# A change to a kernel

A Trainium2 kernel in Tile. Each change is traced through the code before it is run; then its result is given, and at the end why.

## The inputs

From the reference program:

~~~python
D_MODEL = 1024
BATCH = 1
SEQ = 256
DEPTH = 2
CHUNK = 64
N_MIXERS = 2
D_FF = 256 * ((8 * D_MODEL // 3 + 255) // 256)
RMS_EPS = 1e-6
L2_EPS = 1e-6
SC_WIDTH = 3
GDN_HEAD_DIM = 128
GDN_K_HEADS = D_MODEL // 128
GDN_V_HEADS = 2 * GDN_K_HEADS
GDN_KEY_DIM = GDN_K_HEADS * GDN_HEAD_DIM
GDN_VAL_DIM = GDN_V_HEADS * GDN_HEAD_DIM
GDN_CONV_WIDTH = 4
GDN_CONV_DIM = 2 * GDN_KEY_DIM + GDN_VAL_DIM
GDN_IN_DIM = GDN_CONV_DIM + GDN_VAL_DIM + 2 * GDN_V_HEADS
N_SC_LAYERS = (DEPTH + 1) // 2
N_GDN_LAYERS = DEPTH // 2
N_NORMS = 6
kernel_name = "hybrid_shortconv_gdn_macaron_trunk"
_drawn_inputs = setup_inputs
def setup_inputs(seed: int = 0) -> dict:
    key = jax.random.key(seed)
    ks = jax.random.split(key, 16)
    f32 = jnp.float32
    d = D_MODEL
    x = jax.random.normal(ks[0], (BATCH, SEQ, d), f32)
    norm_g = 1.0 + 0.02 * jax.random.normal(ks[1], (DEPTH, N_NORMS, d), f32)
    ffn_w_gate_up = jax.random.normal(ks[2], (DEPTH, 2, d, 2 * D_FF), f32) * d ** -0.5
    ffn_w_down = jax.random.normal(ks[3], (DEPTH, 2, D_FF, d), f32) * D_FF ** -0.5
    sc_w_in = jax.random.normal(ks[4], (N_SC_LAYERS, d, 3 * d), f32) * d ** -0.5
    sc_conv_w = jax.random.normal(ks[5], (N_SC_LAYERS, SC_WIDTH, d), f32) * SC_WIDTH ** -0.5
    sc_w_out = jax.random.normal(ks[6], (N_SC_LAYERS, d, d), f32) * d ** -0.5
    gdn_w_in = jax.random.normal(ks[7], (N_GDN_LAYERS, d, GDN_IN_DIM), f32) * d ** -0.5
    gdn_conv_w = jax.random.normal(ks[8], (N_GDN_LAYERS, GDN_CONV_WIDTH, GDN_CONV_DIM), f32) * GDN_CONV_WIDTH ** -0.5
    gdn_a_log = jnp.log(jax.random.uniform(ks[9], (N_GDN_LAYERS, GDN_V_HEADS), f32, 1.0, 16.0))
    gdn_dt_bias = 1.0 + 0.1 * jax.random.normal(ks[10], (N_GDN_LAYERS, GDN_V_HEADS), f32)
    gdn_norm_w = 1.0 + 0.02 * jax.random.normal(ks[11], (N_GDN_LAYERS, GDN_HEAD_DIM), f32)
    gdn_w_out = jax.random.normal(ks[12], (N_GDN_LAYERS, GDN_VAL_DIM, d), f32) * GDN_VAL_DIM ** -0.5
    return {"x": x, "norm_g": norm_g, "ffn_w_gate_up": ffn_w_gate_up, "ffn_w_down": ffn_w_down,
            "sc_w_in": sc_w_in, "sc_conv_w": sc_conv_w, "sc_w_out": sc_w_out,
            "gdn_w_in": gdn_w_in, "gdn_conv_w": gdn_conv_w, "gdn_a_log": gdn_a_log,
            "gdn_dt_bias": gdn_dt_bias, "gdn_norm_w": gdn_norm_w, "gdn_w_out": gdn_w_out}
def setup_inputs(seed=0):
    import zlib
    import numpy as np
    out = dict(_drawn_inputs(seed))
    spreads = {}
    factors = {'gdn_dt_bias': 57.936, 'gdn_norm_w': 25.236, 'gdn_a_log': 8.0}
    for name, (base, spread) in spreads.items():
        noise = np.random.default_rng([zlib.crc32(name.encode()), seed]).standard_normal(out[name].shape)
        drawn = base * np.exp(spread * noise) if base else spread * noise
        out[name] = __import__('jax').numpy.asarray(drawn.astype(out[name].dtype))
    for name, factor in factors.items():
        out[name] = (out[name] * factor).astype(out[name].dtype)
    return out
~~~

## The kernel

This version passes the check below.

~~~python
from contextlib import ExitStack, nullcontext
import concourse.bass as bass
import concourse.tile as tile
from concourse import mybir
from concourse._compat import with_exitstack
F32 = mybir.dt.float32
F32R = mybir.dt.float32r
AF = mybir.ActivationFunctionType
ALU = mybir.AluOpType
PSUM = bass.MemoryType.PSUM
P = 128
T = 256
NT = 2
D = 1024
KD = D // P
DFF = 2816
NSLAB = DFF // 256
NVH = 16
NG = 4
B32 = 32
EPS = 1e-6
LAG = 6
SPLIT = 1024
HEAD = 2
HEAD0 = 1
NW = 8
NRAW = 3
NSMALL = 22
NBIG = 8
NROW = 3
KQ_WAIT = 3
INV_WAIT = 37
V_WAIT = 4
SCAN_WAIT = 2
ORD = "00111222"
GORD = "00012222"
GSPLIT = 1024
TPOS = 1
DEFER = 4
DEFER0 = 0
ZW1 = 3
ZW2 = 2
SC0 = 3
GUACT = 1
@with_exitstack
def trunk_kernel(ctx: ExitStack, tc: tile.TileContext, x, norm_g, w_gu, w_dn, sc_in, sc_cw, sc_out,
                 gdn_h0, gdn_h1, gdn_a0, gdn_a1, gdn_a2, gdn_v, gdn_z, gdn_cw, gdn_al, gdn_dt, gdn_nw, gdn_out, eye, upper, slower, out, stop=None):
    nc = tc.nc
    V, S, G, PE = nc.vector, nc.scalar, nc.gpsimd, nc.tensor
    const = ctx.enter_context(tc.tile_pool(name="const", bufs=1))
    wp = ctx.enter_context(tc.tile_pool(name="wp", bufs=NW))
    rp = ctx.enter_context(tc.tile_pool(name="rp", bufs=NRAW))
    hp = ctx.enter_context(tc.tile_pool(name="hp", bufs=NSMALL))
    bp = ctx.enter_context(tc.tile_pool(name="bp", bufs=NBIG))
    sp = ctx.enter_context(tc.tile_pool(name="sp", bufs=2))
    ps_acc = ctx.enter_context(tc.tile_pool(name="ps_acc", bufs=4, space=PSUM))
    ps = ctx.enter_context(tc.tile_pool(name="ps", bufs=4, space=PSUM))
    h = [const.tile([P, D], F32, name=f"h{t}") for t in range(NT)]
    for r in (slice(0, 512), slice(512, D)):
        nc.sync.dma_start(h[0][:, r], x[0][:, r])
    ident = const.tile([P, P], F32, name="ident")
    tri_u = const.tile([P, P], F32, name="tri_u")
    tri_s = const.tile([P, P], F32, name="tri_s")
    mhalf = const.tile([P, 8], F32, name="mhalf")
    G.memset(mhalf, -0.5)
    phalf = const.tile([P, 4], F32, name="phalf")
    G.memset(phalf, 0.5)
    def gamma_row(layer, j):
        g = row("gamma")
        nc.sync.dma_start(g, norm_g[layer, j].partition_broadcast(P))
        return g
    class Ticker:
        def __init__(self):
            self.now, self.chains = 0, []
        def start(self, gen, delay=0):
            self.chains.append([self.now + delay, gen])
        def tick(self):
            self.now += 1
            for c in list(self.chains):
                if c[0] <= self.now:
                    try:
                        c[0] = self.now + next(c[1])
                    except StopIteration:
                        self.chains.remove(c)
    tk = Ticker()
    def unit(src, split=SPLIT, after=None):
        n = src.shape[-1]
        raw = rp.tile([P, n], F32, name="raw")
        nc.sync.dma_start(raw, src)
        hi = wp.tile([P, n], F32R, name="whi")
        lo = wp.tile([P, n], F32R, name="wlo")
        for c in range(0, n, split):
            r = slice(c, min(n, c + split))
            with tc.issue_after(after[0]) if after else nullcontext():
                S.activation(hi[:, r], raw[:, r], AF.Copy)
            with tc.issue_after(after[1]) if after else nullcontext():
                V.tensor_tensor(lo[:, r], raw[:, r], hi[:, r], ALU.subtract)
        return hi, lo
    def row(name):
        return sp.tile([P, D], F32, name=name, tag="row", bufs=NROW)
    def slab(shape, dtype, name):
        return hp.tile(shape, dtype, name=name, tag="slab")
    def big(shape, dtype, name):
        return bp.tile(shape, dtype, name=name, tag="big")
    marks = {}
    def load_slab(src, split=SPLIT, order=None):
        us = []
        for q in range(src.shape[0]):
            m = marks[0][int(order[q])] if order else None
            us.append(unit(src[q], 512 if h1[0] and q == 0 else split, m))
            if h1[0] and q == 2:
                nc.sync.dma_start(h[1], x[1])
                h1[0] = False
        return us
    h1 = [True]
    def rstd_of(parts, each=None):
        n = len(parts)
        ss = sp.tile([P, 3], F32, name="ss", bufs=4)
        for i, src in enumerate(parts):
            junk = sp.tile([P, 512], mybir.dt.bfloat16, name="junk", bufs=1)
            sq = S.activation(junk[:, 0:src.shape[-1]], src, AF.Square, scale=1.0 / 32.0, accum_out=ss[:, i:i + 1])
            if each is not None:
                each(i)
        if n == 3:
            G.tensor_scalar(ss[:, 1:2], ss[:, 0:1], ss[:, 1:2], None, ALU.add)
        r = sp.tile([P, 1], F32, name="rstd", bufs=4)
        G.tensor_scalar(r, ss[:, n - 1:n], ss[:, n - 2:n - 1], EPS, ALU.add, ALU.add)
        G.tensor_tensor(r, r, mhalf[:, 0:1], ALU.pow)
        return r, sq.ins
    HALVES = (slice(0, 512), slice(512, D))
    def halves(ap):
        return [ap[:, r] for r in HALVES]
    def pre_norm(t, xh, xl, g):
        r, sq = rstd_of(halves(h[t]))
        xs = row("xs")
        for o, i, gi in zip(halves(xs), halves(h[t]), halves(g)):
            st = V.scalar_tensor_tensor(o, i, r, gi, ALU.mult, ALU.mult).ins
        def turn(after=None):
            for b, o in enumerate(halves(xs)):
                pt = ps.tile([P, 4, P], F32, name="mm")
                with tc.issue_after(after) if after else nullcontext():
                    for k in range(4):
                        PE.transpose(pt[:, k, :], o[:, k * P:(k + 1) * P], ident)
                dh = xh[:, t, 4 * b:4 * b + 4, :]
                a = S.activation(dh, pt, AF.Copy).ins
                v = V.tensor_tensor(xl[:, t, 4 * b:4 * b + 4, :], pt, dh, ALU.subtract).ins
            marks[t] = (None, (sq, st), (a, v))
        return turn
    def post_norm(t, acc, g, dst=None):
        u = row("xs")
        def scale(i):
            a, r = acc[i]
            V.tensor_tensor(u[:, r], a, g[:, r], ALU.mult)
        if dst is None:
            scale(1)
            rstd, sq = rstd_of([a for a, _ in acc])
            scale(0)
        else:
            rstd, sq = rstd_of([a for a, _ in acc], scale)
        for r in HALVES:
            st = V.scalar_tensor_tensor(h[t][:, r], u[:, r], rstd, h[t][:, r], ALU.mult, ALU.add).ins
            if dst is not None:
                nc.sync.dma_start(dst[:, r], h[t][:, r])
        return sq, st
    both = []
    def new_xT():
        x2 = sp.tile([P, 2, NT, KD, P], F32R, name="x2", bufs=1)
        both.append(x2)
        return x2[:, 0], x2[:, 1]
    def act_group(pt, w, t, xh, xl, defer=0):
        per = KD // len(w)
        width = w[0][0].shape[-1] // per
        def part(k):
            c = slice((k % per) * width, (k % per + 1) * width)
            return w[k // per][0][:, c], w[k // per][1][:, c]
        for k in range(KD + defer):
            if k < KD:
                hi, lo = part(k)
                PE.matmul(pt, lhsT=xh[:, t, k, :], rhs=hi, start=(k == 0), stop=False)
                PE.matmul(pt, lhsT=xh[:, t, k, :], rhs=lo, start=False, stop=False)
            if k >= defer:
                j = k - defer
                PE.matmul(pt, lhsT=xl[:, t, j, :], rhs=part(j)[0], start=False, stop=(j == KD - 1))
                if j % 2:
                    tk.tick()
    def head_slabs(ws, xh, xl, evac, mid, defer=DEFER):
        late = None
        for t in range(NT):
            if t == 1:
                mid()
            for i, w in enumerate(ws):
                n = w[0][0].shape[-1] * len(w) // KD
                pt = ps.tile([P, n], F32, name="mm")
                act_group(pt, w, t, xh, xl, 0 if i else defer)
                if late is not None:
                    late()
                late = evac(t, i, pt)
        return late
    def stat_group(ptile, w, col, xh, xl):
        per = KD // len(w)
        width = w[0][0].shape[-1] // per
        for k in range(KD):
            c = (k % per) * width + col
            hi = w[k // per][0][:, c:c + P]
            lo = w[k // per][1][:, c:c + P]
            PE.matmul(ptile, lhsT=hi, rhs=xh[:, :, k, :], start=(k == 0), stop=False)
            PE.matmul(ptile, lhsT=hi, rhs=xl[:, :, k, :], start=False, stop=False)
            PE.matmul(ptile, lhsT=lo, rhs=xh[:, :, k, :], start=False, stop=(k == KD - 1))
            if k % 4 == 3:
                tk.tick()
    def wide_group(w, col):
        pt = ps.tile([P, 2, T], F32, name="mm")
        xx = both[-1]
        per = KD // len(w)
        width = w[0][0].shape[-1] // per
        for k in range(KD):
            c = (k % per) * width + col
            hi = w[k // per][0][:, c:c + P]
            lo = w[k // per][1][:, c:c + P]
            PE.matmul(pt, lhsT=hi, rhs=xx[:, :, :, k, :], start=(k == 0), stop=False)
            PE.matmul(pt[:, 1, :], lhsT=lo, rhs=xx[:, 0, :, k, :], start=False, stop=(k == KD - 1))
            if k % 4 == 3:
                tk.tick()
        return pt
    def total(pt, dst):
        c = sp.tile([P, T], F32, name="corr")
        S.activation(c, pt[:, 1, :], AF.Copy)
        V.tensor_tensor(dst, pt[:, 0, :], c, ALU.add)
    def out_proj(srcs, yh, yl, finish, last, lag=LAG):
        n = len(srcs)
        acc = [[(ps_acc.tile([P, 512], F32, name="acc"), r) for r in HALVES] for _ in range(NT)]
        if last:
            b = ps.tile([P, 512], F32, name="mm")
            acc[1][1:] = [(acc[1][1][0][:, 0:256], slice(512, 768)), (b[:, 0:256], slice(768, D))]
        ws = {}
        def step(t, c, parts=None):
            hi, lo = ws[c]
            for o, r in parts or acc[t]:
                PE.matmul(o, lhsT=yh(c, t), rhs=hi[:, r], start=(c == 0), stop=False)
                PE.matmul(o, lhsT=yh(c, t), rhs=lo[:, r], start=False, stop=False)
                i = PE.matmul(o, lhsT=yl(c, t), rhs=hi[:, r], start=False, stop=(c == n - 1)).ins
            tk.tick()
            return i
        turn = None
        for c in range(n + lag):
            if c < n:
                ws[c] = unit(srcs[c])
                step(0, c)
                if c == n - 1:
                    turn = finish(0, acc[0])
            if c >= lag and not (last and c >= n):
                i = step(1, c - lag)
                if c == n + lag - 1 - TPOS and turn:
                    turn(i)
        if last:
            for part in acc[1]:
                for c in range(n - lag, n):
                    step(1, c, [part])
        def mid():
            turn = finish(1, acc[1])
            if turn:
                turn()
        return mid
    def ffn_proj(layer, ab, xh, xl, mid, head=HEAD):
        src = w_gu[layer, ab]
        hh, hl = [None] * NSLAB, [None] * NSLAB
        def alloc(s):
            if s < NBIG:
                b = big([P, 2, 2, T], F32R, "hb")
                hh[s], hl[s] = b[:, 0], b[:, 1]
            else:
                hh[s] = slab([P, 2, T], F32R, "hh")
                hl[s] = slab([P, 2, T], F32R, "hl")
        for s in range(head):
            alloc(s)
        def evac_head(t, s, pt):
            sg = sp.tile([P, 256], F32, name="sg")
            S.activation(sg, pt[:, 0:256], AF.Silu)
            hf = sp.tile([P, 256], F32, name="hf")
            V.tensor_tensor(hf, sg, pt[:, 256:512], ALU.mult)
            def late():
                tp = ps.tile([P, 2, P], F32, name="mm")
                for j in range(2):
                    PE.transpose(tp[:, j, :], hf[:, j * P:(j + 1) * P], ident)
                dh = hh[s][:, :, t * P:(t + 1) * P]
                S.activation(dh, tp, AF.Copy)
                V.tensor_tensor(hl[s][:, :, t * P:(t + 1) * P], tp, dh, ALU.subtract)
            return late
        late = head_slabs([load_slab(src[s], SPLIT, (ORD if layer + ab else "0222")[4 * s:]) for s in range(head)], xh, xl, evac_head, mid,
                          DEFER if layer + ab else DEFER0)
        for s in range(head, NSLAB):
            alloc(s)
            w = load_slab(src[s])
            for j in range(2):
                pg = wide_group(w, j * P)
                pu = wide_group(w, 256 + j * P)
                if late is not None:
                    late()
                    late = None
                sg = sp.tile([P, T], F32, name="sg")
                total(pg, sg)
                S.activation(sg, sg, AF.Silu)
                hf = sp.tile([P, T], F32, name="hf")
                total(pu, hf)
                V.tensor_tensor(hf, sg, hf, ALU.mult)
                S.activation(hh[s][:, j, :], hf, AF.Copy)
                V.tensor_tensor(hl[s][:, j, :], hf, hh[s][:, j, :], ALU.subtract)
        return slab_view(hh), slab_view(hl)
    def slab_view(hs):
        return lambda c, t: hs[c // 2][:, c % 2, t * P:(t + 1) * P]
    def sc_proj(xh, xl, mid):
        hh, hl, cv = [], [], []
        cw = const.tile([P, KD, 3], F32, name="cw")
        nc.sync.dma_start(cw, sc_cw)
        for s in range(4):
            cv.append(slab([P, 2, T], F32, "cv"))
        def evac_head(t, s, pt):
            sg = sp.tile([P, 256], F32, name="sg")
            S.activation(sg, pt[:, 0:256], AF.Copy)
            hf = sp.tile([P, 256], F32, name="hf")
            V.tensor_tensor(hf, sg, pt[:, 256:512], ALU.mult)
            def late():
                tp = ps.tile([P, 2, P], F32, name="mm")
                for j in range(2):
                    PE.transpose(tp[:, j, :], hf[:, j * P:(j + 1) * P], ident)
                S.activation(cv[s][:, :, t * P:(t + 1) * P], tp, AF.Copy)
            return late
        y = []
        late = head_slabs([load_slab(sc_in[s], SPLIT, ORD[4 * s:]) for s in range(HEAD)], xh, xl, evac_head, mid)
        def conv(s):
            yc = slab([P, 2, T], F32, "yc")
            for j in range(2):
                ch = 2 * s + j
                V.tensor_scalar(yc[:, j, :], cv[s][:, j, :], cw[:, ch, 2:3], None, ALU.mult)
                for k in (1, 2):
                    V.scalar_tensor_tensor(yc[:, j, k:], cv[s][:, j, 0:T - k], cw[:, ch, 2 - k:3 - k],
                                           yc[:, j, k:], ALU.mult, ALU.add)
            y.append(yc)
        for s in range(4):
            if s >= HEAD:
                w = load_slab(sc_in[s])
                for j in range(2):
                    pc = wide_group(w, j * P)
                    pv = wide_group(w, 256 + j * P)
                    sg = sp.tile([P, T], F32, name="sg")
                    total(pc, sg)
                    hf = sp.tile([P, T], F32, name="hf")
                    total(pv, hf)
                    V.tensor_tensor(cv[s][:, j, :], sg, hf, ALU.mult)
                    if late is not None:
                        late()
                        late = None
                        for i in range(HEAD):
                            conv(i)
                conv(s)
        for s in range(2):
            w = load_slab(sc_in[4 + s])
            for i in range(2):
                ab = big([P, 2, 2, T], F32R, "hb")
                a, b = ab[:, 0], ab[:, 1]
                hh.append(a)
                hl.append(b)
                hf = sp.tile([P, 2, T], F32, name="yb")
                for j in range(2):
                    total(wide_group(w, (2 * i + j) * P), hf[:, j, :])
                V.tensor_tensor(hf, y[2 * s + i], hf, ALU.mult)
                S.activation(a, hf, AF.Copy)
                V.tensor_tensor(b, hf, a, ALU.subtract)
        return slab_view(hh), slab_view(hl)
    def gdn_proj(xh, xl, mid):
        nc.sync.dma_start(tri_u, upper)
        nc.sync.dma_start(tri_s, slower)
        cw = const.tile([P, 32, 4], F32, name="gcw")
        nc.sync.dma_start(cw, gdn_cw)
        nw = const.tile([P, 1], F32, name="gnw")
        nc.sync.dma_start(nw, gdn_nw)
        al = const.tile([P, NVH], F32, name="al")
        nc.sync.dma_start(al, gdn_al.partition_broadcast(P))
        dtb = const.tile([P, NVH], F32, name="dtb")
        nc.sync.dma_start(dtb, gdn_dt.partition_broadcast(P))
        def small(name, n=2 * NVH):
            return const.tile([P, n], F32, name=name)
        ba = small("ba", 4 * NVH).rearrange("p (t n) -> p t n", t=NT)
        beta = small("beta").rearrange("p (t n) -> p t n", t=NT)
        g = small("glog").rearrange("p (t n) -> p t n", t=NT)
        dec = [[None] * NG for _ in range(NT)]
        etail = small("etail", NVH)
        eg = small("eg", NVH)
        def bc(ap, n):
            return ap.unsqueeze(1).broadcast_to([P, n, ap.shape[-1]])
        def side_bank():
            return (ps if tail[0] else ps_acc).tile([P, 4, P], F32, name="mm" if tail[0] else "acc")
        tail = [False]
        def gates():
            def sm(name):
                return sp.tile([P, NT, NVH], F32, name=name, bufs=1)
            a, u, e, z, q = sm("ga"), sm("gb"), sm("gc"), sm("gd"), sm("ge")
            G.tensor_tensor(a, ba[:, :, NVH:], bc(dtb, NT), ALU.add)
            G.tensor_scalar(u, a, 0.0, -2.0, ALU.max, ALU.mult)
            G.tensor_tensor(e, a, u, ALU.add)
            S.activation(e, e, AF.Exp)
            S.activation(al, al, AF.Exp)
            S.activation(beta, ba[:, :, 0:NVH], AF.Exp, scale=-1.0)
            V.tensor_scalar(z, e, 2.0, None, ALU.add)
            V.reciprocal(z, z)
            V.tensor_tensor(z, z, e, ALU.mult)
            V.tensor_tensor(u, z, z, ALU.mult)
            V.tensor_scalar(q, u, 1.0 / 19.0, None, ALU.mult)
            for k in (17, 15, 13, 11, 9, 7, 5, 3):
                V.scalar_tensor_tensor(q, q, 1.0 / k, u, ALU.add, ALU.mult)
            V.scalar_tensor_tensor(q, q, 1.0, z, ALU.add, ALU.mult)
            V.tensor_scalar(a, a, 0.0, None, ALU.max)
            V.scalar_tensor_tensor(q, q, 2.0, a, ALU.mult, ALU.add)
            V.scalar_tensor_tensor(g, q, -1.0, bc(al, NT), ALU.mult, ALU.mult)
            G.tensor_scalar(beta, beta, 1.0, None, ALU.add)
            V.reciprocal(beta, beta)
            pg = side_bank().rearrange("p a b -> p (a b)")[:, 0:2 * NVH].rearrange("p (t n) -> p t n", t=NT)
            PE.matmul(pg[:, 0, :], lhsT=tri_s, rhs=g[:, 0, :], start=True, stop=True)
            PE.matmul(pg[:, 1, :], lhsT=tri_u, rhs=g[:, 1, :], start=True, stop=True)
            S.activation(etail, pg[:, 0, :], AF.Exp)
            S.activation(eg, pg[:, 1, :], AF.Exp)
        def decays():
            gus = []
            for gi in range(NG):
                gu = big([P, NT, 4, P], F32, "gu")
                for t in range(NT):
                    if 2 * gi + t < GUACT:
                        for hv in range(4):
                            S.activation(gu[:, t, hv, :], tri_u, AF.Copy, scale=g[:, t, 4 * gi + hv:4 * gi + hv + 1])
                        continue
                    V.tensor_tensor(gu[:, t], bc(tri_u, 4),
                                    g[:, t, 4 * gi:4 * gi + 4].unsqueeze(2).broadcast_to([P, 4, P]), ALU.mult)
                gus.append(gu)
            while not convs:
                yield 1
            for gi in range(NG):
                for t in range(NT):
                    pd = side_bank()
                    PE.matmul(pd, lhsT=tri_s, rhs=gus[gi][:, t], start=True, stop=True)
                    d = slab([P, 4, P], F32, "dec")
                    last_exp[0] = S.activation(d, pd, AF.Exp).ins
                    G.affine_select(d, d, pattern=[[0, 4], [1, P]], compare_op=ALU.is_ge, fill=0.0, base=0,
                                    channel_multiplier=-1)
                    dec[t][gi] = d
                if gi % 2:
                    yield 1
            dec_done[0] = True
            while convs:
                kq_silu(*convs.pop(0))
        dec_done, convs = [False], []
        last_exp = [None]
        def silu(o, i):
            with tc.issue_after(last_exp[0]):
                S.activation(o, i, AF.Silu)
        kq = [None] * KD
        kq1 = [None] * KD
        ktok = const.tile([P, KD, P], F32, name="ktok")
        KQ = [[None] * NT for _ in range(NG)]
        Dsc, nk, eq, wt = [None] * NG, [None] * NG, [None] * NG, [None] * NG
        Ld = row("blk").rearrange("p (a b) -> p a b", a=B32)
        def conv(dst, src, ch):
            S.activation(dst, src, AF.Copy, scale=cw[:, ch, 3:4])
            for j in (1, 2, 3):
                V.scalar_tensor_tensor(dst[:, j:], src[:, 0:T - j], cw[:, ch, 3 - j:4 - j],
                                       dst[:, j:], ALU.mult, ALU.add)
        raws, kq_time = {}, [0] * KD
        def kq_raw(kh, c, src):
            if kh not in raws:
                raws[kh] = slab([P, 2, T], F32, "kq")
            conv(raws[kh][:, c, :], src, c * KD + kh)
            if c == 1:
                if dec_done[0]:
                    kq_silu(kh, raws[kh])
                else:
                    convs.append((kh, raws[kh]))
        def kq_silu(kh, t_):
            silu(t_, t_)
            kq[kh], kq_time[kh] = t_, tk.now
        def kq_chain():
            for gi in range(NG):
                ss = sp.tile([P, NT, 2, 2], F32, name="kss", bufs=2)
                k1 = slab([P, 2, 2, P], F32, "kq1")
                pkq = []
                for i in range(2):
                    kh = 2 * gi + i
                    while kq[kh] is None or tk.now < kq_time[kh] + KQ_WAIT:
                        yield 1
                    tp = side_bank().rearrange("p (t c) d -> p t c d", t=NT)
                    for t in range(NT):
                        for c in range(2):
                            PE.transpose(tp[:, t, c, :], kq[kh][:, c, t * P:(t + 1) * P], ident)
                    pk = side_bank().rearrange("p (t c) d -> p t c d", t=NT)
                    for t in range(NT):
                        PE.matmul(pk[:, t, :, :], lhsT=kq[kh][:, 0, t * P:(t + 1) * P],
                                  rhs=kq[kh][:, :, t * P:(t + 1) * P], start=True, stop=True)
                    pkq.append(pk)
                    S.activation(ktok[:, kh, :], tp[:, 0, 0, :], AF.Copy)
                    S.activation(k1[:, i, :, :], kq[kh][:, :, P:], AF.Copy)
                    kq1[kh] = k1[:, i, :, :]
                    for t in range(NT):
                        for c in range(2):
                            junk = sp.tile([P, 512], mybir.dt.bfloat16, name="junk", bufs=1)
                            S.activation(junk[:, 0:P], tp[:, t, c, :], AF.Square, accum_out=ss[:, t, c, i:i + 1])
                    yield 1
                while dec[1][gi] is None:
                    yield 1
                G.tensor_scalar(ss, ss, EPS, None, ALU.add)
                rk = sp.tile([P, NT, 2], F32, name="rk", bufs=2)
                V.reciprocal(rk, ss[:, :, 0, :])
                dd = small(f"dsc{gi}", 8).rearrange("p (t n) -> p t n", t=NT)
                for t in range(NT):
                    G.tensor_tensor(dd[:, t, :].rearrange("p (k v) -> p k v", k=2),
                                    beta[:, t, 4 * gi:4 * gi + 4].rearrange("p (k v) -> p k v", k=2),
                                    rk[:, t, :].unsqueeze(2).broadcast_to([P, 2, 2]), ALU.mult)
                for t in range(NT):
                    m = big([P, 4, 2, P], F32, "KQ")
                    for hv in range(4):
                        V.scalar_tensor_tensor(m[:, hv, :, :], pkq[hv // 2][:, t, :, :], dd[:, t, hv:hv + 1],
                                               bc(dec[t][gi][:, hv, :], 2), ALU.mult, ALU.mult)
                    KQ[gi][t] = m
                    for b in range(4):
                        r = slice(b * B32, (b + 1) * B32)
                        o = Ld[r, :, 8 * gi + t:8 * gi + t + 7:2].rearrange("p i v -> p v i")
                        i_ = m[r, :, 0, b * B32:(b + 1) * B32]
                        S.activation(o, i_, AF.Copy)
                n = small(f"nk{gi}", 4).rearrange("p (t n) -> p t n", t=NT)
                G.tensor_tensor(n, ss[:, :, 0, :], phalf.rearrange("p (t n) -> p t n", t=NT), ALU.pow)
                q = small(f"eq{gi}", 4).rearrange("p (t n) -> p t n", t=NT)
                G.tensor_scalar(q, ss[:, :, 1, :], 128.0 * EPS, None, ALU.mult)
                w = small(f"wt{gi}", 4)
                G.tensor_tensor(w, etail[:, 4 * gi:4 * gi + 4], dd[:, 0, :], ALU.mult)
                Dsc[gi], nk[gi], eq[gi], wt[gi] = dd, n, q, w
                yield 1
            tk.start(invert())
        inv_done = [False] * NG
        def invert():
            LL = row("blk").rearrange("p (a b) -> p a b", a=B32)
            V.transpose(LL, Ld)
            X = row("blk").rearrange("p (a b) -> p a b", a=B32)
            G.memset(X, 0.0)
            G.memset(X.rearrange("p i c -> p (i c)")[:, 0:B32 * B32:B32 + 1], 1.0)
            for j in range(B32 - 1):
                n, m = B32 - 1 - j, j + 1
                tmp = sp.tile([P, 256], F32, name="sg")
                tv = tmp[:, 0:n * m].rearrange("p (i c) -> p i c", i=n)
                V.tensor_tensor(tv, LL[:, j + 1:, j:j + 1].broadcast_to([P, n, m]),
                                X[:, j:j + 1, 0:m].broadcast_to([P, n, m]), ALU.mult)
                V.tensor_tensor(X[:, j + 1:, 0:m], X[:, j + 1:, 0:m], tv, ALU.subtract)
            Xd = row("blk").rearrange("p (a b) -> p a b", a=B32)
            V.transpose(Xd.rearrange("p h c -> p c h"), X.rearrange("p i c -> p c i"))
            Yd = row("blk").rearrange("p (a b) -> p a b", a=B32)
            V.transpose(Yd.rearrange("p h i -> p i h"), X)
            T1 = row("blk").rearrange("p (a b) -> p a b", a=B32)
            for gi in range(NG):
                for t in range(NT):
                    for b in range(4):
                        r = slice(b * B32, (b + 1) * B32)
                        G.tensor_copy(KQ[gi][t][r, :, 0, r], Yd[r, 8 * gi + t:8 * gi + t + 7:2, :])
            yield INV_WAIT
            for half in range(2):
                hs = slice(16 * half, 16 * half + 16)
                gis = (2 * half, 2 * half + 1)
                E = {}
                for gi in gis:
                    E[gi] = slab([P, 8, 64], F32, "E64")
                    for b in range(2):
                        r = slice(b * B32, (b + 1) * B32)
                        G.tensor_copy(E[gi][r, :, r], Xd[r, 8 * gi:8 * gi + 8, :])
                    G.memset(E[gi][0:B32, :, B32:], 0.0)
                pt = side_bank().rearrange("p a (b c) -> p (a b) c", c=B32)
                for x in range(16):
                    ht = 16 * half + x
                    m = KQ[ht // 8][ht % 2]
                    for b in (0, 2):
                        r0, r1 = slice(b * B32, (b + 1) * B32), slice((b + 1) * B32, (b + 2) * B32)
                        PE.matmul(pt[r1, x, :], lhsT=m[r0, (ht // 2) % 4, 0, r1], rhs=Xd[r0, ht, :],
                                  start=True, stop=True)
                for b in (1, 3):
                    r = slice(b * B32, (b + 1) * B32)
                    S.activation(T1[r, hs, :], pt[r], AF.Copy)
                yield 1
                py = side_bank().rearrange("p a (b c) -> p (a b) c", c=B32)
                for x in range(16):
                    ht = 16 * half + x
                    for b in (0, 2):
                        r0, r1 = slice(b * B32, (b + 1) * B32), slice((b + 1) * B32, (b + 2) * B32)
                        PE.matmul(py[r0, x, :], lhsT=T1[r1, ht, :], rhs=Yd[r1, ht, :], start=True, stop=True)
                    PE.matmul(py[B32:64, x, :], lhsT=Yd[B32:64, ht, :], rhs=T1[B32:64, ht, :], start=True, stop=True)
                for gi in gis:
                    x0 = 8 * (gi % 2)
                    S.activation(E[gi][B32:64, :, 0:B32], py[B32:64, x0:x0 + 8, :], AF.Copy, scale=-1.0)
                    for t in range(NT):
                        for b in (0, 2):
                            r0, r1 = slice(b * B32, (b + 1) * B32), slice((b + 1) * B32, (b + 2) * B32)
                            S.activation(KQ[gi][t][r0, :, 0, r1], py[r0, x0 + t:x0 + t + 7:2, :], AF.Copy, scale=-1.0)
                yield 1
                lo, up = slice(0, 64), slice(64, P)
                for gi in gis:
                    pz = side_bank().rearrange("p a (b c) -> p (a b) c", c=64)
                    for x in range(8):
                        PE.matmul(pz[up, x, :], lhsT=KQ[gi][x % 2][lo, x // 2, 0, up], rhs=E[gi][lo, x, :],
                                  start=True, stop=True)
                    S.activation(E[gi][up], pz[up], AF.Copy)
                yield 1
                for gi in gis:
                    pw = side_bank().rearrange("p a (b c) -> p (a b) c", c=64)
                    for x in range(8):
                        PE.matmul(pw[lo, x, :], lhsT=E[gi][up, x, :], rhs=KQ[gi][x % 2][up, x // 2, 0, up],
                                  start=True, stop=True)
                    for t in range(NT):
                        S.activation(KQ[gi][t][lo, :, 0, up], pw[lo, t:t + 7:2, :], AF.Copy, scale=-1.0)
                    inv_done[gi] = True
        nv = [None] * NG
        def v_pair(gi, i, pt, tiles):
            vc = sp.tile([P, 2, T], F32, name="yb")
            for j in range(2):
                conv(vc[:, j, :], pt[:, j, :], 16 + 4 * gi + 2 * i + j)
            silu(vc, vc)
            yield V_WAIT
            tp = ps.tile([P, NT, 2, P], F32, name="mm")
            for t in range(NT):
                for j in range(2):
                    PE.transpose(tp[:, t, j, :], vc[:, j, t * P:(t + 1) * P], ident)
            for t in range(NT):
                S.activation(tiles[t][:, 2 * i:2 * i + 2, :], tp[:, t, :, :], AF.Copy,
                             scale=nk[gi][:, t, i:i + 1])
            if i == 1:
                nv[gi] = tiles
        oS = [[None] * NG for _ in range(NT)]
        osc = [[None] * NG for _ in range(NT)]
        def solve(gi, t, r):
            pu = side_bank()
            for hv in range(4):
                PE.matmul(pu[:, hv, :], lhsT=KQ[gi][t][:, hv, 0, :], rhs=r[:, hv, :], start=True, stop=True)
            y = slab([P, 4, P], F32, "ysol")
            S.activation(y, pu, AF.Copy)
            yield SCAN_WAIT
            return y
        def intra(gi, t, y):
            po = side_bank()
            for hv in range(4):
                PE.matmul(po[:, hv, :], lhsT=KQ[gi][t][:, hv, 1, :], rhs=y[:, hv, :],
                          start=True, stop=True)
            return po
        def out_scale(gi, t, o):
            ss = sp.tile([P, 4], F32, name="oss", bufs=2)
            for hv in range(4):
                junk = sp.tile([P, 512], mybir.dt.bfloat16, name="junk", bufs=1)
                S.activation(junk[:, 0:P], o[:, hv, :], AF.Square, accum_out=ss[:, hv:hv + 1])
            r = small(f"osc{gi}_{t}", 4)
            G.tensor_scalar(ss, ss, 1.0 / 128.0, None, ALU.mult)
            G.tensor_tensor(r.rearrange("p (k v) -> p k v", k=2), ss.rearrange("p (k v) -> p k v", k=2),
                            eq[gi][:, t, :].unsqueeze(2).broadcast_to([P, 2, 2]), ALU.add)
            G.tensor_tensor(r, r, mhalf[:, 0:4], ALU.pow)
            osc[t][gi] = r
            oS[t][gi] = o
        def scan(gi):
            while nv[gi] is None or not inv_done[gi]:
                yield 1
            yield SC0
            y = yield from solve(gi, 0, nv[gi][0])
            yw = row("yw")[:, 0:4 * P].rearrange("p (a b) -> p a b", a=4)
            for hv in range(4):
                V.tensor_scalar(yw[:, hv, :], y[:, hv, :], wt[gi][:, hv:hv + 1], None, ALU.mult)
            po = intra(gi, 0, y)
            o = slab([P, 4, P], F32, "oS")
            S.activation(o, po, AF.Copy)
            yield SCAN_WAIT
            pS = side_bank()
            for i in range(2):
                PE.matmul(pS[:, 2 * i:2 * i + 2, :], lhsT=ktok[:, 2 * gi + i, :], rhs=yw[:, 2 * i:2 * i + 2, :],
                          start=True, stop=True)
            St = row("St")[:, 0:4 * P].rearrange("p (a b) -> p a b", a=4)
            S.activation(St, pS, AF.Copy)
            out_scale(gi, 0, o)
            yield SCAN_WAIT
            pp, pq = side_bank(), side_bank()
            for c, dst in ((0, pp), (1, pq)):
                for i in range(2):
                    PE.matmul(dst[:, 2 * i:2 * i + 2, :], lhsT=kq1[2 * gi + i][:, c, :],
                              rhs=St[:, 2 * i:2 * i + 2, :], start=True, stop=True)
            r = row("rsol")[:, 0:4 * P].rearrange("p (a b) -> p a b", a=4)
            o = slab([P, 4, P], F32, "oS")
            for hv in range(4):
                c = slice(4 * gi + hv, 4 * gi + hv + 1)
                V.scalar_tensor_tensor(r[:, hv, :], pp[:, hv, :], eg[:, c], nv[gi][1][:, hv, :],
                                       ALU.mult, ALU.subtract)
            for hv in range(4):
                c = slice(4 * gi + hv, 4 * gi + hv + 1)
                S.activation(o[:, hv, :], pq[:, hv, :], AF.Copy, scale=eg[:, c])
            yield SCAN_WAIT
            y = yield from solve(gi, 1, r)
            po = intra(gi, 1, y)
            V.tensor_tensor(o, o, po, ALU.subtract)
            out_scale(gi, 1, o)
        hh = [[None] * NG for _ in range(NT)]
        hl = [[None] * NG for _ in range(NT)]
        def z_chain(gi, t, zs):
            while osc[t][gi] is None:
                yield 1
            yield ZW1
            for hv in range(4):
                V.scalar_tensor_tensor(zs[:, hv, :], oS[t][gi][:, hv, :], osc[t][gi][:, hv:hv + 1], zs[:, hv, :],
                                       ALU.mult, ALU.mult)
            yield ZW2
            tp = ps.tile([P, 4, P], F32, name="mm")
            for hv in range(4):
                PE.transpose(tp[:, hv, :], zs[:, hv, :], ident)
            ab = big([P, 2, 4, P], F32R, "hb")
            a, b = ab[:, 0], ab[:, 1]
            S.activation(a, tp, AF.Copy, scale=nw)
            V.scalar_tensor_tensor(b, tp, nw, a, ALU.mult, ALU.subtract)
            hh[t][gi], hl[t][gi] = a, b
        def z_group(gi):
            w = load_slab(gdn_z[gi])
            for t in range(NT):
                pt = ps.tile([P, 512], F32, name="mm")
                act_group(pt, w, t, xh, xl)
                zs = slab([P, 4, P], F32, "zs")
                silu(zs, pt.rearrange("p (h d) -> p h d", h=4))
                tk.start(z_chain(gi, t, zs))
        craw = [slab([P, 2, T], F32, "craw") for _ in range(4)]
        order = [(kh, c) for kh in range(KD) for c in range(2)]
        heads = [order[0:3], order[3:7]]
        def evac_head(t, s, pt):
            n = len(heads[s])
            if s == 0:
                S.activation(ba[:, t, :], pt[:, 0:2 * NVH], AF.Copy)
                pt = pt[:, 2 * NVH:]
                if t == 1:
                    gates()
                    tk.start(decays())
            tok = sp.tile([P, 4, P], F32, name="yb")
            S.activation(tok[:, 0:n, :], pt.rearrange("p (h d) -> p h d", h=n), AF.Copy)
            def late():
                tp = ps.tile([P, 4, P], F32, name="mm")
                for i in range(n):
                    PE.transpose(tp[:, i, :], tok[:, i, :], ident)
                for i, (kh, c) in enumerate(heads[s]):
                    S.activation(craw[kh][:, c, t * P:(t + 1) * P], tp[:, i, :], AF.Copy)
            return late
        def head_tail(late):
            yield 1
            late()
            for kh, c in order[0:7]:
                kq_raw(kh, c, craw[kh][:, c, :])
        tk.start(head_tail(head_slabs([load_slab(gdn_h0, GSPLIT, GORD), load_slab(gdn_h1, GSPLIT, GORD[4:])], xh, xl, evac_head, mid, 0)))
        tk.start(kq_chain())
        pt = None
        for src, tiles in ((gdn_a0, order[7:11]), (gdn_a1, order[11:15]), (gdn_a2, order[15:16])):
            w = load_slab(src)
            for i, (kh, c) in enumerate(tiles):
                if i % 2 == 0:
                    pt = ps.tile([P, 2, T], F32, name="mm")
                stat_group(pt[:, i % 2, :], w, i * P, xh, xl)
                kq_raw(kh, c, pt[:, i % 2, :])
        def v_group(gi):
            w = load_slab(gdn_v[gi])
            tiles = [slab([P, 4, P], F32, "nv") for _ in range(NT)]
            tk.start(scan(gi))
            for i in range(2):
                pt = ps.tile([P, 2, T], F32, name="mm")
                for j in range(2):
                    stat_group(pt[:, j, :], w, (2 * i + j) * P, xh, xl)
                tk.start(v_pair(gi, i, pt, tiles))
        for gi in range(NG - 1):
            z_group(gi)
        for gi in range(NG):
            v_group(gi)
        z_group(NG - 1)
        tail[0] = True
        def view(hs):
            def get(c, t):
                while hs[t][c // 4] is None:
                    tk.tick()
                return hs[t][c // 4][:, c % 4, :]
            return get
        return view(hh), view(hl)
    seq = []
    for layer in range(2):
        seq += [(layer, 0, 'ffn', 0), (layer, 2, 'mix', None), (layer, 4, 'ffn', 1)]
    seq = seq[:stop]
    xT = new_xT()
    g0 = gamma_row(0, 0)
    nc.sync.dma_start(ident, eye)
    pre_norm(0, *xT, g0)()
    mid = lambda xT=xT: pre_norm(1, *xT, g0)()
    for i, (layer, jn, kind, ab) in enumerate(seq):
        last = i == len(seq) - 1
        xh, xl = xT
        if kind == 'ffn':
            hh, hl = ffn_proj(layer, ab, xh, xl, mid, HEAD if i else HEAD0)
            src = [w_dn[layer, ab, c] for c in range(DFF // P)]
        else:
            if layer == 0:
                hh, hl = sc_proj(xh, xl, mid)
                src = [sc_out[c] for c in range(KD)]
            else:
                hh, hl = gdn_proj(xh, xl, mid)
                src = [gdn_out[c] for c in range(NVH)]
        gpost = gamma_row(layer, jn + 1)
        if kind == 'ffn':
            G.tensor_scalar(gpost, gpost, 0.5, None, ALU.mult)
        gpre = None
        if not last:
            gpre = gamma_row(seq[i + 1][0], seq[i + 1][1])
            xT = new_xT()
        def finish(t, acc, last=last, xT=xT, gpost=gpost, gpre=gpre):
            post_norm(t, acc, gpost, out[t] if last else None)
            return None if last else pre_norm(t, *xT, gpre)
        mid = out_proj(src, hh, hl, finish, last)
    mid()
def layout(x, norm_g, ffn_w_gate_up, ffn_w_down, sc_w_in, sc_conv_w, sc_w_out,
           gdn_w_in, gdn_conv_w, gdn_a_log, gdn_dt_bias, gdn_norm_w, gdn_w_out):
    import numpy as np
    def slabs(w, groups, width):
        w = np.asarray(w)
        n = w.shape[1] // (groups * width)
        w = w.reshape(4, 2, P, groups, n, width).transpose(4, 0, 2, 1, 3, 5)
        return np.ascontiguousarray(w.reshape(n, 4, P, 2 * groups * width))
    def cols(parts, n):
        w = np.concatenate(parts, axis=1)
        return c(w.reshape(n, KD // n, P, w.shape[1]).transpose(0, 2, 1, 3).reshape(n, P, -1))
    def c(a):
        return np.ascontiguousarray(a)
    gu = np.asarray(ffn_w_gate_up)
    dn = np.asarray(ffn_w_down)
    sc = np.asarray(sc_w_in)[0]
    gw = np.asarray(gdn_w_in)[0]
    ba = gw[:, 6 * D:]
    kqt = np.stack([gw[:, D:2 * D].reshape(D, KD, P), gw[:, :D].reshape(D, KD, P)], axis=2).reshape(D, 2 * D)
    gcw = np.asarray(gdn_conv_w)[0]
    gcw = np.concatenate([gcw[:, D:2 * D], gcw[:, :D], gcw[:, 2 * D:]], axis=1)
    return {
        "x": c(np.asarray(x).reshape(NT, P, D)),
        "norm_g": c(norm_g),
        "w_gu": c([[slabs(gu[i, j], 2, 256) for j in range(2)] for i in range(2)]),
        "w_dn": c(dn.reshape(2, 2, DFF // P, P, D)),
        "sc_in": c(np.concatenate([slabs(sc[:, D:], 2, 256), slabs(sc[:, :D], 1, 512)])),
        "sc_cw": c(np.asarray(sc_conv_w)[0].reshape(3, KD, P).transpose(2, 1, 0)),
        "sc_out": c(np.asarray(sc_w_out)[0].reshape(KD, P, D)),
        "gdn_h0": cols([ba, kqt[:, 0:3 * P]], 4),
        "gdn_h1": cols([kqt[:, 3 * P:7 * P]], 4),
        "gdn_a0": cols([kqt[:, 7 * P:11 * P]], 4),
        "gdn_a1": cols([kqt[:, 11 * P:15 * P]], 4),
        "gdn_a2": cols([kqt[:, 15 * P:]], 1),
        "gdn_v": slabs(gw[:, 2 * D:4 * D], 1, 512),
        "gdn_z": slabs(gw[:, 4 * D:6 * D], 1, 512),
        "gdn_cw": c(gcw.reshape(4, 32, P).transpose(2, 1, 0)),
        "gdn_al": c(np.asarray(gdn_a_log)[0]),
        "gdn_dt": c(np.asarray(gdn_dt_bias)[0]),
        "gdn_nw": c(np.asarray(gdn_norm_w)[0].reshape(P, 1)),
        "gdn_out": c(np.asarray(gdn_w_out)[0].reshape(NVH, P, D)),
        "eye": np.eye(P, dtype=np.float32),
        "upper": np.triu(np.ones((P, P), np.float32)),
        "slower": np.tril(np.ones((P, P), np.float32), -1),
    }
def kernel(**inputs):
    import concourse.bacc as bacc
    from concourse.bass_utils import run_bass_kernel_spmd
    arrays = layout(**inputs)
    nc = bacc.Bacc("TRN2", target_bir_lowering=False, num_devices=1)
    args = [nc.dram_tensor(f"in_{n}", a.shape, mybir.dt.from_np(a.dtype), kind="ExternalInput").ap()
            for n, a in arrays.items()]
    args.append(nc.dram_tensor("out", (NT, P, D), F32, kind="ExternalOutput").ap())
    with tile.TileContext(nc) as tc:
        trunk_kernel(tc, *args)
    r = run_bass_kernel_spmd(nc, [{f"in_{n}": a for n, a in arrays.items()}], core_ids=[0])
    return r.results[0]["out"].reshape(1, T, D)
~~~

## The check

Each version is built for the chip and then run in the instruction-level simulator with its race detector on. The run must end, and the outputs must be finite and agree with the reference within bounds. A version can fail by a data race, a semaphore race, a deadlock, NaN or inf, wrong values, a read of memory that it has not written, or a refusal by the build. The simulator fills memory that was never written with NaN and refuses most reads of bytes that still belong to an earlier tile. Tile gives a tile its slot at its first write; tiles of one tag take their slots in the order in which the code first writes them, while other ready work may be reordered; a deadlock over slots is found when the kernel is built.

## Change 1, to the kernel above

~~~diff
--- before.py
+++ after.py
@@ -29,7 +29,7 @@
 NBIG = 8
 NROW = 3
 KQ_WAIT = 3
-INV_WAIT = 37
+INV_WAIT = 4
 V_WAIT = 4
 SCAN_WAIT = 2
 ORD = "00111222"
@@ -414,6 +414,7 @@
             V.scalar_tensor_tensor(g, q, -1.0, bc(al, NT), ALU.mult, ALU.mult)
             G.tensor_scalar(beta, beta, 1.0, None, ALU.add)
             V.reciprocal(beta, beta)
+        def gate_sums():
             pg = side_bank().rearrange("p a b -> p (a b)")[:, 0:2 * NVH].rearrange("p (t n) -> p t n", t=NT)
             PE.matmul(pg[:, 0, :], lhsT=tri_s, rhs=g[:, 0, :], start=True, stop=True)
             PE.matmul(pg[:, 1, :], lhsT=tri_u, rhs=g[:, 1, :], start=True, stop=True)
@@ -433,6 +434,7 @@
                 gus.append(gu)
             while not convs:
                 yield 1
+            gate_sums()
             for gi in range(NG):
                 for t in range(NT):
                     pd = side_bank()
@@ -546,6 +548,7 @@
                 V.tensor_tensor(tv, LL[:, j + 1:, j:j + 1].broadcast_to([P, n, m]),
                                 X[:, j:j + 1, 0:m].broadcast_to([P, n, m]), ALU.mult)
                 V.tensor_tensor(X[:, j + 1:, 0:m], X[:, j + 1:, 0:m], tv, ALU.subtract)
+                yield 1
             Xd = row("blk").rearrange("p (a b) -> p a b", a=B32)
             V.transpose(Xd.rearrange("p h c -> p c h"), X.rearrange("p i c -> p c i"))
             Yd = row("blk").rearrange("p (a b) -> p a b", a=B32)
@@ -746,8 +749,8 @@
                 kq_raw(kh, c, craw[kh][:, c, :])
         tk.start(head_tail(head_slabs([load_slab(gdn_h0, GSPLIT, GORD), load_slab(gdn_h1, GSPLIT, GORD[4:])], xh, xl, evac_head, mid, 0)))
         tk.start(kq_chain())
-        pt = None
-        for src, tiles in ((gdn_a0, order[7:11]), (gdn_a1, order[11:15]), (gdn_a2, order[15:16])):
+        for z, (src, tiles) in enumerate(((gdn_a0, order[7:11]), (gdn_a1, order[11:15]), (gdn_a2, order[15:16]))):
+            z_group(z)
             w = load_slab(src)
             for i, (kh, c) in enumerate(tiles):
                 if i % 2 == 0:
@@ -763,8 +766,6 @@
                 for j in range(2):
                     stat_group(pt[:, j, :], w, (2 * i + j) * P, xh, xl)
                 tk.start(v_pair(gi, i, pt, tiles))
-        for gi in range(NG - 1):
-            z_group(gi)
         for gi in range(NG):
             v_group(gi)
         z_group(NG - 1)
~~~

### Trace

1. The diff, hunk by hunk.
 - `INV_WAIT` goes from 37 to 4.
 - The `pg` bank, its two matmuls and `etail`/`eg` leave `gates` for `gate_sums`.
 - `decays` calls `gate_sums()` after `while not convs` (tag `acc`).
 - `invert` yields once per trip of its 31-trip loop (tag `row`: `Ld`, `LL`, `X`; tag `sg`).
 - `z_group(0..2)` now run before a0, a1 and a2 (tags `mm`, `slab`).
 - The three z groups before `v_group` go.

2. `gate_sums`: who writes `g`, `etail` and `eg` first? `gates()` runs immediately before `tk.start(decays())`, so `g` is written before the sums. `etail` is first read in `kq_chain` after `dec[1][gi]` exists, and `eg` is first read in `scan`; both follow. `pg` and the `pd` tiles rotate through four `acc` banks, each freed by an Exp. Closed.

3. Is `last_exp[0]` still None at the first `silu(zs, ...)`? `act_group` ticks at j = 1, 3, 5, 7. On z tick 1 `head_tail` yields; on tick 2 it fills `convs`. On tick 3 `decays` does gi 0 and 1, on tick 4 gi 2 and 3. The `silu` comes after tick 4, so the Exp instruction exists. On tick 5 `dec_done` is set and three `kq_silu` run. Closed.

4. Slab slots (22). Early order: craw 4, kq 4, dec 8, zs, kq1, zs: 19 first writes before any reuse is needed. kq and dec then fall free as `kq_chain` runs. Late on, kq1 4 + zs 8 + nv 8 = 20, plus two `E64` = 22. The second pair of `E64` follows the first pair's last matmul. The count stays within 22.

5. Ticks after a2. Let T be `tk.now` at `kq_raw(7, 1)`; `kq_time[7]` = T. `kq_chain` passes kh 7 at T+3 (`KQ_WAIT` 3), builds KQ at T+4, and at T+5 calls `tk.start(invert())`. `tick` iterates `list(self.chains)`, so `invert` first runs at T+6. Trip j = 0 is at T+6, j = 15 at T+21, j = 30 at T+36. `Xd`, `Yd` and the `G.tensor_copy` calls come at T+37, then `yield INV_WAIT` resumes at T+41.

6. How many ticks does `gdn_proj` still supply? `stat_group` ticks at k = 3 and 7; four `v_group` calls of four groups give 32. `z_group(3)` gives 2 × 4 = 8. The last is T+40. Before the change three z groups added 24, giving 64, and inversion resumed at T+43, well inside. Now both halves of the inversion are traced only when `view.get` ticks inside `out_proj`.

7. What writes the `row` tag between T+40 and T+41? After `gdn_proj` returns, `gpost = gamma_row(...)` and `gpre = gamma_row(...)` each do `row("gamma")` and a DMA into it. `NROW` is 3. First writes in code order: `Ld`, `LL`, `X`, `Xd`, `Yd`, gpost, gpre, `T1`. `T1`'s `tile()` call at T+37 reserves nothing; its first write is `S.activation(T1[r, hs, :], pt[r], AF.Copy)` at T+41.

8. Slots by hand. `Ld`, `LL`, `X` fill the three. `Ld` frees after `V.transpose(LL, Ld)`, so `Xd` takes it; `LL` frees after the loop, so `Yd` takes it. `X` frees after both transposes, so gpost takes it. gpre then needs one of `Xd`, `Yd` or gpost.

9. Can any of those free?
 - gpost is read in `finish`, which needs the accumulators, hence `hh`, `osc`, `scan`, and finally the inversion.
 - `Yd` is read by `PE.matmul(py[r0, x, :], lhsT=T1[r1, ht, :], rhs=Yd[r1, ht, :], ...)`, which needs `T1`.
 - `Xd` is read in the first stage of both halves. Half 1's `E64` pair is slabs 23 and 24 of step 4's count, so it needs half 0's `E64` to go, which needs `py` and so `T1`.
 `T1` is behind gpre in the tag's order, and gpre waits for a slot held by `Xd`, `Yd` or gpost. Even without the `Xd` argument, `T1` would need a further slot, and `Yd` and gpost give none while `yw`, `St` and `rsol` also queue behind it.

10. Is the one-tick margin real? The suspicious count is the start tick: the list copy forbids running `invert` at T+5, and 31 yields plus 4 make 35, so 6 + 35 = 41 > 40. No tick lies between `kq_raw(7, 1)` and `v_group(0)` beyond those counted. The circle stands.

11. Weighing: gates, Silu order and slabs close. The `row` tag forms a cycle, gpre → `Xd`/`Yd` → `T1` → gpre, fixed by code order rather than timing. The expected result is a slot deadlock found at build.

Verdict before the run: it deadlocks (chance of passing: 4 in 100).

### Result

The version deadlocked.

~~~text
DeadlockException: Deadlock detected!
Tile E64_8400 (needed by I-8401, InstTensorCopy from kernel.py::571) is waiting for a slot of tag 'slab' of pool 'hp' (bufs=22); all of that tag's slots are held by E64_8256, E64_8260, kq1_6513, kq1_6783, kq1_6910, kq1_7198, nv_7372, nv_7373, nv_7568, nv_7569, nv_7750, nv_7751, nv_7932, nv_7933, zs_6618, zs_6666, zs_6995, zs_7022, zs_7283, zs_7310, zs_8168, zs_8239.
Tile gamma_8243 (needed by I-8244, InstDMACopy from kernel.py::70) is waiting for a slot of tag 'row' of pool 'sp' (bufs=3); all of that tag's slots are held by blk_8177, blk_8179, gamma_8241.
Tile whi_9060 (needed by I-9062, InstActivation from kernel.py::95) is waiting for a slot of tag 'whi' (without tag= or offset=, a tile's tag is its name) of pool 'wp' (bufs=8); all of that tag's slots are held by whi_8252, whi_8870, whi_8928, whi_8944, whi_8960, whi_8984, whi_9008, whi_9042.
Tile raw_9112 (needed by I-9113, InstDMACopy from kernel.py::89) is waiting for a slot of tag 'raw' (without tag= or offset=, a tile's tag is its name) of pool 'rp' (bufs=3); all of that tag's slots are held by raw_9058, raw_9076, raw_9094.
If the tiles on a line above must be live at the same time, raise bufs= for their tag or give some of them another tag.
  line 867, in kernel: with tile.TileContext(nc) as tc:
~~~

## Trying a fix

Steps 5 to 9 found this: gamma_8243 is `gpre`, stuck behind blk_8177 and blk_8179 (`Xd`, `Yd`) and gamma_8241 (`gpost`), while `T1` queues behind it; E64_8400 is half 1's pair. `T1` must be written before T+40, so the loop should yield on fewer trips.

~~~diff
--- before.py
+++ after.py
@@ -549,5 +549,6 @@
                                 X[:, j:j + 1, 0:m].broadcast_to([P, n, m]), ALU.mult)
                 V.tensor_tensor(X[:, j + 1:, 0:m], X[:, j + 1:, 0:m], tv, ALU.subtract)
-                yield 1
+                if j % 3 == 2:
+                    yield 1
             Xd = row("blk").rearrange("p (a b) -> p a b", a=B32)
             V.transpose(Xd.rearrange("p h c -> p c h"), X.rearrange("p i c -> p c i"))
~~~

Ten yields, j = 2 to 29, end the loop at T+16; `INV_WAIT` 4 resumes at T+20, where `T1` is first written, and both halves finish at T+26. Both gammas then follow every `blk` row. Relative to `v_group(0)` the passing kernel resumed at 19, so the resumption moves one tick and slabs stay within 22. The risk is a value or race fault behind the deadlock, in the moved z groups or `gate_sums`; neither looks likely. Chance of passing: 88 in 100.

The patched version passed the check.

The run confirms that resuming at T+20 removes the circle and that no second fault fails the check; the patched version was not run on a chip. It cures the fault and keeps the moved z groups, `gate_sums` and `INV_WAIT` 4, giving up 21 of 31 yields. "must be written before T+40" is too strict: a write traced on tick T+40 still precedes the gammas. E64_8400 is one tile of half 1's pair.

## Why change 1 failed

The deciding rule, from the statement of Tile under "The check": tiles of one tag are first written in the order in which the code writes them, and a tile gets its slot at that first write.

Before the change nothing but the tick count kept `T1` ahead of the gammas. Three z groups after a2 gave 24 ticks more, 64 in all, so the resumption at T+43 fell inside `v_group`.

On a chip. The build stops while the instructions are being ordered, so no program exists and nothing reaches a chip.

The trace in hindsight. The forecast of a deadlock was right, by the real cause. Steps 5 and 6 decided it and hold: 31 + 4 = 35 after T+6, against 4 × 8 + 8 = 40 ticks. The result bears out step 8's slot assignment, with two `blk` tiles and one `gamma` held and a second `gamma` waiting. It also supports step 9's claim that `Xd` cannot free, since an `E64` tile waits; the 22 slab holders are the 4 + 8 + 8 + 2 of step 4. The patched version supports the diagnosis: it changes only how often the loop yields, and it passes with the moved z groups and `gate_sums` in place.

To carry over. When a change adds yields to a tick-scheduled generator or moves work that drives it, count the ticks left after the generator first runs against the sum of the waits that it yields. If it resumes past the last tick, check which tiles of its tag the following code first writes ahead of it.
